# A change to a kernel

A Trainium2 kernel in Tile for eight cores. Each change is traced through the code before it is run; then its result is given, and at the end why.

## The inputs

From the reference program:

~~~python
D_MODEL = 1024
BATCH = 1
SEQ = 512
DEPTH = 2
N_MIXERS = 2
N_HEADS = 16
HEAD_DIM = D_MODEL // N_HEADS
Q_BLOCK = 128
SSM_GROUP = 16
N_GROUPS = D_MODEL // SSM_GROUP
STATE = 64
D_FF = ((8 * D_MODEL // 3 + 127) // 128) * 128
CONV_W = 3
N_ATTN = (DEPTH + 1) // 2
N_SSM = DEPTH // 2
EPS = 1e-6
DT_MIN = 1e-3
DT_MAX = 1e-1
kernel_name = "hybrid_stickbreak_s5_convffn_adaln"
_drawn_inputs = setup_float32
def setup_float32(seed: int = 0) -> dict:
    key = jax.random.key(0)
    ks = iter(jax.random.split(key, 40))
    nrm = lambda shape, std: jax.random.normal(next(ks), shape, jnp.float32) * std
    D, G, P, H, F = D_MODEL, N_GROUPS, STATE, SSM_GROUP, D_FF
    n_idx = jnp.arange(P, dtype=jnp.float32)
    inp = {}
    inp["x"] = nrm((BATCH, SEQ, D), 1.0)
    inp["c"] = nrm((BATCH, D), 1.0)
    inp["norm_mix"] = 1.0 + nrm((DEPTH, D), 0.02)
    inp["norm_ffn"] = 1.0 + nrm((DEPTH, D), 0.02)
    inp["w_mod"] = nrm((DEPTH, D, 6 * D), 0.5 * D ** -0.5)
    inp["b_mod"] = nrm((DEPTH, 6 * D), 0.02)
    inp["w_qkv"] = nrm((N_ATTN, D, 3 * D), D ** -0.5)
    inp["w_o_attn"] = nrm((N_ATTN, D, D), D ** -0.5)
    inp["w_in_ssm"] = nrm((N_SSM, D, D), D ** -0.5)
    inp["a_re"] = -0.5 + nrm((N_SSM, G, P), 0.01)
    inp["a_im"] = math.pi * n_idx + nrm((N_SSM, G, P), 0.01)
    inp["log_dt"] = jax.random.uniform(next(ks), (N_SSM, G), jnp.float32,
                                       math.log(DT_MIN), math.log(DT_MAX))
    inp["b_re"] = nrm((N_SSM, G, P, H), (2 * H) ** -0.5)
    inp["b_im"] = nrm((N_SSM, G, P, H), (2 * H) ** -0.5)
    inp["c_re"] = nrm((N_SSM, G, H, P), (2 * P) ** -0.5 * 4.0)
    inp["c_im"] = nrm((N_SSM, G, H, P), (2 * P) ** -0.5 * 4.0)
    inp["d_skip"] = nrm((N_SSM, D), 1.0)
    inp["w_glu"] = nrm((N_SSM, D, D), D ** -0.5)
    inp["b_glu"] = nrm((N_SSM, D), 0.02)
    inp["w_o_ssm"] = nrm((N_SSM, D, D), D ** -0.5)
    inp["w_up"] = nrm((DEPTH, D, 2 * F), D ** -0.5)
    inp["conv_w"] = nrm((DEPTH, CONV_W, 2 * F), CONV_W ** -0.5)
    inp["conv_b"] = nrm((DEPTH, 2 * F), 0.02)
    inp["w_down"] = nrm((DEPTH, F, D), F ** -0.5)
    inp["norm_out"] = 1.0 + nrm((D,), 0.02)
    inp["w_fin"] = nrm((D, 2 * D), 0.5 * D ** -0.5)
    inp["b_fin"] = nrm((2 * D,), 0.02)
    return inp
def setup_float32(seed=0):
    import zlib
    import numpy as np
    out = dict(_drawn_inputs(seed))
    spreads = {}
    factors = {'norm_mix': 8.0,
     'norm_ffn': 7.087,
     'a_re': 64.0,
     'b_im': 2.688,
     'c_im': 2.677,
     'b_glu': 64.0,
     'conv_b': 7.45,
     'norm_out': 8.333,
     'b_re': 2.978,
     'c_re': 2.949,
     'b_fin': 2.902}
    for name, (base, spread) in spreads.items():
        noise = np.random.default_rng([zlib.crc32(name.encode()), seed]).standard_normal(out[name].shape)
        drawn = base * np.exp(spread * noise) if base else spread * noise
        out[name] = __import__('jax').numpy.asarray(drawn.astype(out[name].dtype))
    for name, factor in factors.items():
        out[name] = (out[name] * factor).astype(out[name].dtype)
    return out
def setup_inputs():
    return {k: jnp.asarray(v).astype(jnp.bfloat16) for k, v in setup_float32(0).items()}
~~~

## The kernel

This version passes the check below. Parts that the changes do not touch are left out, as marked.

~~~python
import contextlib
import math
import concourse.bass as bass
from concourse import mybir
F32 = mybir.dt.float32
BF16 = mybir.dt.bfloat16
I32 = mybir.dt.int32
ALU = mybir.AluOpType
ACTF = mybir.ActivationFunctionType
AX = mybir.AxisListType
CORES = ("core_a", "core_b", "hbm")
GROUPS = [list(range(8))]
EPS = 1e-6
MAGIC = 12582912.0
FT = (128, 128, 96)
HT = 256
def input_shard_spec():
    return {
# ... lines 19 to 21 left out
        "w_o_attn": (None, None, CORES),
        "w_in_ssm": (None, None, CORES),
        "w_glu": (None, None, CORES),
        "w_o_ssm": (None, None, CORES),
# ... lines 26 to 34 left out
        "w_down": (None, CORES, None),
    }
def kernel(tc, ins, outs):
    nc = tc.nc
# ... lines 39 to 48 stand in the diff
        gpool = es.enter_context(tc.sbuf_pool(name="gath", bufs=5))
        pp = es.enter_context(tc.psum_pool(name="psum", bufs=3))
        pb = es.enter_context(tc.psum_pool(name="psumb", bufs=1))
        pz = es.enter_context(tc.psum_pool(name="psumz", bufs=2))
        def ps(shape=(128, 512), dt=F32):
            return pp.tile(list(shape), dt, name="ps", tag="ps")
        def psb(shape=(128, 512), dt=F32):
            return pb.tile(list(shape), dt, name="psb", tag="psb")
        def zt(shape=(128, 2, 512)):
            return pz.tile(list(shape), F32, name="zt", tag="zt")
        def ct(shape, dt, name):
            return cp.tile(list(shape), dt, name=name)
# ... lines 61 to 70 left out
        def exchange(dst, src, stream, **kw):
            with tc.collective(replica_groups=GROUPS, shared_outs=[dst], sems=1, stream=stream) as cc:
                inc = cc.remote_dma_broadcast_einops(dst, src, remote_sem=cc.sems[0], **kw)
# ... lines 74 to 79 left out
        S.dma_start(out=c_nat[:], in_=ins["c"].rearrange("o p -> p o"))
        wm = [None, None]
        wm[0] = cp.tile([128, 6144], BF16, name="wm0", tag="w12", bufs=1)
        S.dma_start(out=wm[0][:, 0:2048], in_=ins["w_mod"][0][:, 0:2048])
# ... lines 84 to 96 left out
        A.dma_start(out=bnat[:], in_=ins["b_mod"].rearrange("l (t p) -> (l t) p", p=128))
        A.dma_start(out=vecs[0:16, :], in_=ins["norm_mix"].rearrange("l (k p) -> (l k) p", p=128))
        A.dma_start(out=vecs[16:32, :], in_=ins["norm_ffn"].rearrange("l (k p) -> (l k) p", p=128))
        idf = ct([128, 128], F32, "idf")
        G.memset(idf[:], 0.0)
        G.affine_select(out=idf[:], in_=idf[:], compare_op=ALU.not_equal, fill=1.0, base=0,
                        pattern=[[-1, 128]], channel_multiplier=1)
        idb = ct([128, 128], BF16, "idb")
# ... lines 105 to 110 left out
        G.affine_select(out=ntri[:], in_=nones[:], compare_op=ALU.is_gt, fill=0.0, base=0,
                        pattern=[[-1, 128]], channel_multiplier=1)
        msk = ct([128, 128], BF16, "msk")
        G.affine_select(out=msk[:], in_=ones[:], compare_op=ALU.is_gt, fill=0.0, base=0,
                        pattern=[[1, 128]], channel_multiplier=-1)
# ... lines 116 to 124 left out
        vec1 = ct([26, 128], BF16, "vec1")
        vecA = ct([8, 128], BF16, "vecA")
        G.dma_start(out=ldt[:], in_=ins["log_dt"][0].rearrange("(p g) -> p g", g=2))
        G.dma_start(out=vecA[0:4, :], in_=ins["a_re"][0].rearrange("(p g) s -> p (g s)", g=2))
        G.dma_start(out=vecA[4:8, :], in_=ins["a_im"][0].rearrange("(p g) s -> p (g s)", g=2))
# ... lines 130 to 132 left out
        V.scalar_tensor_tensor(cact[:], cth[:], 1.0, c_nat[:], ALU.add, ALU.mult)
# ... lines 134 to 136 left out
        V.tensor_tensor(c2[:, 1:2], cact[:], c2[:, 0:1], ALU.subtract)
        def gemv(segs, nt, name, stream, alloc):
            p = alloc([128, nt, 2])
            T = 0
            for (w, n) in segs:
                for i in range(n):
                    mm(p[:, T, :], w[:, 128 * i:128 * i + 128], c2[:])
                    T += 1
            m = ct([128, nt], F32, name)
            V.tensor_reduce(m[:], p[:], AX.X, ALU.add)
            gates[name] = m
            r = wt([128, 8, 64], F32, "modr", bufs=1)
            allgather(r[:, :, 0:nt], m[:], stream)
# ... lines 150 to 156 stand in the diff
        after(w_qkv[0:1, 0, 2, 0:1], gates["mA"])
        load_qkv(2)
        b_nat = [ct([128, 4, 16], BF16, f"b_nat{i}") for i in range(2)]
        c_natm = [ct([128, 2, 64], BF16, f"c_natm{i}") for i in range(2)]
        cwn = ct([8, 2, 352], BF16, "cwn")
        for gv in range(2):
            after(cwn[0:1, gv, 0:1], gates["mA"])
            G.dma_start(out=cwn[0:6, gv, :], in_=ins["conv_w"].rearrange("l t f -> (l t) f")[:, bass.ds(pid * 352 + 2816 * gv, 352)])
            G.dma_start(out=cwn[6:8, gv, :], in_=ins["conv_b"][:, bass.ds(pid * 352 + 2816 * gv, 352)])
        for i, (bn, cn) in enumerate((("b_re", "c_re"), ("b_im", "c_im"))):
            after(b_nat[i][0:1, 0, 0:1], gates["mA"])
            G.dma_start(out=b_nat[i][:], in_=ins[bn][0].rearrange("(p g) s h -> p (g s) h", g=2).rearrange("p q h -> q p h"))
            after(c_natm[i][0:1, 0, 0:1], gates["mA"])
            G.dma_start(out=c_natm[i][:], in_=ins[cn][0].rearrange("g h s -> (g h) s").unsqueeze(1).broadcast_to([128, 2, 64]))
        after(x_nat[1][0:1, 0, 0:1], gates["mA"])
        load_x(1)
        S.dma_start(out=vec1[0:8, :], in_=ins["norm_out"].rearrange("(k p) -> k p", p=128))
        S.dma_start(out=vec1[8:9, :], in_=ins["b_glu"][:, :])
        S.dma_start(out=vec1[9:10, :], in_=ins["d_skip"][:, :])
        S.dma_start(out=vec1[10:26, :], in_=ins["b_fin"].rearrange("(t p) -> t p", p=128))
        after(wm[0][0:1, 2048:2049], MA)
        S.dma_start(out=wm[0][:, 2048:6144], in_=ins["w_mod"][0][:, 2048:6144])
        wsq = {nm: ct([128, 8, 128], BF16, nm) for nm in ("w_o_attn", "w_in_ssm", "w_glu", "w_o_ssm")}
        w_up, w_down = [None, None], [None, None]
        def load_sq(nm):
            after(wsq[nm][0:1, 0, 0:1], MA)
            S.dma_start(out=wsq[nm][:], in_=ins[nm][0].rearrange("(k p) c -> p k c", p=128))
        def load_ffn(l, g):
            w_up[l] = cp.tile([128, 8, 2, 352], BF16, name=f"w_up{l}", tag=("w12b", "w12")[l], bufs=1)
            w_down[l] = cp.tile([128, 3, 1024], BF16, name=f"w_down{l}", tag="w6", bufs=2)
            for gv in range(2):
                after(w_up[l][0:1, 0, gv, 0:1], g)
                S.dma_start(out=w_up[l][:, :, gv, :],
                            in_=ins["w_up"][l].rearrange("(k p) c -> p k c", p=128)[:, :, bass.ds(pid * 352 + 2816 * gv, 352)])
            after(w_down[l][0:1, 0, 0:1], g)
            S.dma_start(out=w_down[l][:, 0:2, :], in_=ins["w_down"][l][0:256, :].rearrange("(k p) c -> p k c", p=128))
            after(w_down[l][0:1, 2, 0:1], g)
            S.dma_start(out=w_down[l][0:96, 2, :], in_=ins["w_down"][l][256:352, :])
        load_sq("w_o_attn")
        load_ffn(0, MA)
        wm[1] = cp.tile([128, 6144], BF16, name="wm1", tag="w12", bufs=1)
        wfin = ct([128, 2048], BF16, "wfin")
        def tvec(src, n, name):
            p = psb([128, n], BF16)
            nc.tensor.transpose(p[:], src[:], idb[0:n, 0:n])
            o = ct([128, n], F32, name)
            V.tensor_copy(o[:], p[:])
            return o
        vT = tvec(vecs, 32, "vT")
# ... lines 206 to 220 left out
        def rbc(r):
            hl = wt([128, 2, 2], BF16, "rhl")
            V.tensor_copy(hl[:, :, 0], r[:])
            V.tensor_tensor(hl[:, :, 1], r[:], hl[:, :, 0], ALU.subtract)
            p = ps([128, HT])
            for t in range(2):
                for i in range(2):
                    mm(p[:, 128 * t:128 * t + 128], hl[:, t, i:i + 1].broadcast_to([128, 128]), idb[:],
                       start=(i == 0), stop=(i == 1))
            R = wt([128, HT], F32, "Rb", bufs=3)
            A.activation(R[:], p[:], ACTF.Copy)
            return R
        xT = [ct([128, 8, HT], BF16, f"xT{h}") for h in range(2)]
        r0 = [None, None]
        R0 = [None, None]
        def xprep(h):
            for k2 in range(4):
                tp = ps([128, 2, HT], BF16)
                for k in range(2):
                    for t in range(2):
                        nc.tensor.transpose(tp[:, k, 128 * t:128 * t + 128],
                                            x_nat[h][:, t, 128 * (2 * k2 + k):128 * (2 * k2 + k) + 128], idb[:])
                V.tensor_copy(xT[h][:, 2 * k2:2 * k2 + 2, :], tp[:])
            ss0 = wt([128, 2], F32, "ss0")
            for t in range(2):
                sj = wt([128, 1024], BF16, "sqj", bufs=1)
                A.activation(sj[:], x_nat[h][:, t, :], ACTF.Square, accum_out=ss0[:, t:t + 1])
# ... lines 248 to 254 stand in the diff
            return o
        def modvec(M, t0, b0, name):
            o = ct([128, 8], F32, name)
            b = bT[:, b0:b0 + 8] if b0 < 96 else vT1[:, b0 - 86:b0 - 78]
            V.tensor_tensor(o[:], M[:, t0:t0 + 8], b, ALU.add)
            return o
        def scalevec(M, t0, b0, g, name):
            o = modvec(M, t0, b0, name)
            V.scalar_tensor_tensor(o[:], o[:], 1.0, g, ALU.add, ALU.mult)
            return o
        def bfvec(v, name):
            o = ct([128, 8], BF16, name)
            V.tensor_copy(o[:], v[:])
            return o
# ... lines 269 to 274 stand in the diff
            src = w_qkv[:, k, 0:2, :].rearrange("p a c -> p (a c)")
            gates["wa"] = A.activation(wq2[k // 4][:, k % 4, 0, :], src, ACTF.Copy, scale=s0[:, k:k + 1])
            V.scalar_tensor_tensor(wq2[k // 4][:, k % 4, 1, :], src, s0[:, k:k + 1], wq2[k // 4][:, k % 4, 0, :], ALU.mult, ALU.subtract)
            gates["w"] = V.tensor_scalar(wv1[:, k, :], w_qkv[:, k, 2, :], s0[:, k:k + 1], None, ALU.mult)
        vTA = tvec(vecA, 8, "vTA")
        ldx = ct([4, 128], BF16, "ldx")
        V.tensor_copy(ldx[:].rearrange("p (g s) -> p g s", g=2), ldt[:].unsqueeze(2).broadcast_to([4, 2, 64]))
        lps = psb([128, 4], BF16)
        nc.tensor.transpose(lps[:], ldx[:], idb[0:4, 0:4])
        dt = ct([128, 4], F32, "dt")
        A.activation(dt[:], lps[:], ACTF.Exp)
        with tc.issue_after(gates["w"].ins):
# ... lines 287 to 358 left out
            for i in range(2):
                cps2 = psb([128, 4, 2, 16], BF16)
                nc.tensor.transpose(cps2[:].rearrange("p a b c -> p (a b c)"), c_natm[i][:].rearrange("p a b -> p (a b)"), idb[:])
# ... lines 362 to 365 left out
            with tc.issue_after(gates["sin"].ins):
                A.preload_act_table_set("softplus")
        qk = [[ct([128, 2, HT], BF16, f"qk{h}{i}") for i in range(2)] for h in range(2)]
        vb = [ct([128, 2, 128], BF16, f"vb{h}") for h in range(2)]
        shp = ps([128, 132])
        for i in range(2):
            for k in range(8):
                mm(shp[:, 128 + i:129 + i], w_qkv[:, k, i, :], sh0[:, k:k + 1], start=(k == 0), stop=(k == 7))
        for k in range(8):
# ... lines 375 to 382 stand in the diff
                for k in range(8):
                    mm(vp[:, t, :], xT[h][:, k, 128 * t:128 * t + 128], wv1[:, k, :], start=(k == 0), stop=(k == 7))
            qp = zt([128, 2, 512])
            for k in range(8):
                for i in range(2):
                    for hl in range(2):
# ... lines 389 to 411 stand in the diff
                for gv in range(2):
                    for tp_ in range(3):
                        sc = cwT[0:n, i, gv, 3 * l + tp_:3 * l + tp_ + 1]
                        V.tensor_scalar(diag[0:n, i, gv, tp_, 0:n], idb[0:n, 0:n], sc, None, ALU.mult)
            return diag
        def scores(h, kh):
            diag = h == kh
            z = zt()
            wd = 384 if diag else 512
            for hd in range(2):
                hs = slice(64 * hd, 64 * hd + 64)
                for kk in range(2):
                    q0 = 128 if (diag and kk == 1) else 0
                    for n, (a, b) in enumerate(((0, 0), (1, 0), (0, 1))):
                        mma(z[:, hd, 256 * kk:256 * kk + HT - q0], qk[kh][1][hs, a, 128 * kk:128 * kk + 128],
                            qk[h][0][hs, b, q0:HT], start=(kk == 0 and n == 0))
            sp = s4([128, 2, 512], F32, "sp")
            with tc.issue_after(gates["sin"].ins):
                A.activation(sp[:, :, 0:wd], z[:, :, 0:wd], ACTF.Softplus, scale=0.125)
            sb = wt([128, 2, 512], BF16, "spb", bufs=3)
            if diag:
                V.tensor_tensor(sb[:].rearrange("p h (b c) -> p h b c", b=2)[:, :, :, 0:128],
                                sp[:].rearrange("p h (b c) -> p h b c", b=2)[:, :, :, 0:128],
                                msk[:].unsqueeze(1).unsqueeze(1).broadcast_to([128, 2, 2, 128]), ALU.mult)
                V.tensor_copy(sb[:, :, 128:256], sp[:, :, 128:256])
            else:
                V.tensor_copy(sb[:, :, 0:wd], sp[:, :, 0:wd])
            return z, sp, sb, wd, diag
        def weights(grp, later):
            z, sp, sb, wd, diag = grp
            for hd in range(2):
                hi = slice(256, 384) if diag else slice(256, 512)
                c1 = slice(128, 256) if diag else slice(0, 256)
                mma(z[:, hd, hi], ntri[:], sb[:, hd, hi])
                mma(z[:, hd, 0:256], ntri[:], sb[:, hd, 0:256])
                mma(z[:, hd, c1], nones[:], sb[:, hd, hi])
                for lsb in later:
                    for kk in range(2):
                        mma(z[:, hd, 256 * kk:256 * kk + 256], nones[:], lsb[:, hd, 0:256])
# ... lines 451 to 457 stand in the diff
            return w
        def pv(o, w, kh, diag, first):
            for hd in range(2):
                hs = slice(64 * hd, 64 * hd + 64)
                mma(o[hs, 0:HT], vb[kh][:, 0, hs], w[:, hd, 0:256], start=first)
                if diag:
                    mma(o[hs, 128:HT], vb[kh][:, 1, hs], w[:, hd, 256:384])
                else:
                    mma(o[hs, 0:HT], vb[kh][:, 1, hs], w[:, hd, 256:512])
        streams = ("A", "B")
        o_all = []
        def o_send(h, o):
            oT = wt([128, HT], BF16, "oT")
            gates["oT"] = A.activation(oT[:], o[:], ACTF.Copy)
# ... lines 472 to 507 stand in the diff
                gates["proj"] = mm(p[:], w[:, k, :], src[:, k, 0:HT], start=(k == 0), stop=(k == 7))
            return p
        def sumsq(x, pay):
            sq = wt([128, HT], BF16, "sq")
            gates["sq"] = A.activation(sq[:], x[:], ACTF.Square)
            sp_ = ps([128, 2])
            for t in range(2):
                gates["ssmm"] = mm(sp_[:, t:t + 1], sq[:, 128 * t:128 * t + 128], ones[:, 0:1])
            gates["pay"] = V.tensor_copy(pay[:, HT:HT + 4].bitcast(F32), sp_[:])
        def gather_norm(pay, h):
            allp = gat()
            allgather(allp[:].bitcast(I32), pay[:].bitcast(I32), streams[h])
# ... lines 520 to 532 stand in the diff
            pad = ct([128, 3, 2], F32, name + "_pad")
            for i, n in enumerate(FT):
                pq = psb([128, 2])
                for gv in range(2):
                    for k in range(8):
                        mm(pq[0:n, gv:gv + 1], w_up[l][:, k, gv, 128 * i:128 * i + n], shv_[:, k:k + 1],
                           start=(k == 0), stop=(k == 7))
                V.tensor_scalar(pad[0:n, i, :], pq[0:n, :], -1.0, None, ALU.mult)
                for gv in range(2):
                    V.scalar_tensor_tensor(bias[0:n, i, gv:gv + 1], pq[0:n, gv:gv + 1], wsum[0:n, i, gv, l:l + 1],
# ... lines 543 to 549 stand in the diff
            R = None
            us = []
            def up(i):
                nonlocal R
                n = FT[i]
                p = ps([128, 2, HT])
                for gv in range(2):
                    for k in range(8):
                        mm(p[0:n, gv, :], w_up[l][:, k, gv, 128 * i:128 * i + n], allp[:, k, 0:HT], start=(k == 0), stop=(k == 7))
                if R is None:
                    R = rbc(r)
                u = wt([128, 2, HT + 2], BF16, f"u{i}", bufs=2)
                if h == 0:
                    V.tensor_copy(u[0:n, :, 0:2], pad[0:n, i, :].unsqueeze(2).broadcast_to([n, 2, 2]))
                else:
                    V.tensor_copy(u[0:n, :, 0:2], halo[(l, i)][0:n, :, HT:HT + 2])
                V.tensor_tensor(u[0:n, :, 2:HT + 2], p[0:n, :, :], R[0:n, :].unsqueeze(1).broadcast_to([n, 2, HT]), ALU.mult)
                halo[(l, i)] = u
                us.append(u)
            def conv(i):
                n = FT[i]
                p = ps([128, 2, HT])
                for gv in range(2):
# ... lines 573 to 590 stand in the diff
                for o in range(4):
                    for i, n in enumerate(FT):
                        mm(p[:, o, :], w_down[l][0:n, i, 128 * (4 * o2 + o):128 * (4 * o2 + o) + 128], act[0:n, i, :],
                           start=(i == 0), stop=(i == 2))
                if o2 == 0:
                    A.activation(dsend[:, 0:4, :], p[:], ACTF.Copy)
                else:
                    A.activation(dsend[:, 4:6, :], p[:, 0:2, :], ACTF.Copy)
# ... lines 599 to 605 stand in the diff
                mm(p[:], idb[:], drecv[:, k, 0:HT], start=(k == 0), stop=(k == 7))
# ... lines 607 to 625 stand in the diff
        for (dst, m, n0, neg) in ((aB, bb, 0, False), (CA, cc_, 1, True)):
            arb = ar[:, :, n0:n0 + 8].rearrange("p a n -> p n a").unsqueeze(3).broadcast_to(sh4)
# ... lines 628 to 634 stand in the diff
                    E.tensor_tensor(ta[:], arb, (m0b, m1b)[ri], ALU.mult)
                    E.tensor_tensor(tb[:], aib, (m1b, m0b)[ri], ALU.mult)
                    if ri == 0:
                        E.tensor_tensor(ta[:], ta[:], tb[:], ALU.subtract)
                    elif neg:
                        V.scalar_tensor_tensor(ta[:], ta[:], -1.0, tb[:], ALU.mult, ALU.subtract)
                    else:
                        E.tensor_tensor(ta[:], ta[:], tb[:], ALU.add)
# ... lines 643 to 649 stand in the diff
            for j2 in range(4):
                tp = psb([128, 4, 128], BF16)
                for a in range(2):
                    for ri in range(2):
                        nc.tensor.transpose(tp[:, a * 2 + ri, :], aBv[:, ri, 7 - (2 * j2 + a), :], idb[:])
                A.activation(vB[:, 2 * j2:2 * j2 + 2, :, :].rearrange("p a b c -> p (a b c)"),
                             tp[:].rearrange("p a c -> p (a c)"), ACTF.Copy)
            Kbd = ct([128, 8, 128], BF16, "Kbd")
            G.memset(Kbd[:], 0.0)
            kps = psb([128, 8, 32])
            for tau in range(8):
                for p in range(4):
                    for ri in range(2):
                        mm(kps[32 * p:32 * p + 32, tau, :], aBv[:, ri, tau, 32 * p:32 * p + 32], cpadb[:, ri, p, :],
                           start=(ri == 0), stop=(ri == 1), skip_group_check=True)
# ... lines 665 to 676 stand in the diff
        V.tensor_scalar(g11[:], g11[:], 0.5, None, ALU.mult)
        s1f = own(scalevec(M1, 32, 80, vT[:, 24:32], "s1fa"), "s1f")
        sh1f = bfvec(modvec(M1, 24, 72, "sh1fa"), "sh1f")
        g21 = own(modvec(M1, 40, 88, "g21a"), "g21")
        sf = own(scalevec(M1, 56, 104, vT1[:, 0:8], "sfa"), "sf")
# ... lines 682 to 695 stand in the diff
            up_ = proj_own(wsq["w_in_ssm"], hall)
            R = rbc(r)
            ut = wt([128, HT], F32, "ut")
            V.tensor_tensor(ut[:], up_[:], R[:], ALU.mult)
# ... lines 700 to 720 stand in the diff
            V.tensor_tensor(t1[:], t1[:], t2[:], ALU.add)
            if h:
                carry = wt([128, 4, 2], F32, "carry")
                V.tensor_tensor(carry[:], prev["Z"][:, :, :, 31], mag[:, :, 8:9].broadcast_to([128, 4, 2]), ALU.mult)
                V.tensor_tensor(t1[:, :, :, 0], t1[:, :, :, 0], carry[:], ALU.add)
            Z = wt([128, 4, 2, 32], F32, "Z")
            fl = "p a r c -> p (a r c)"
            V.tensor_tensor_scan(Z[:].rearrange(fl), dec[:].rearrange(fl), t1[:].rearrange(fl), 0.0, ALU.mult, ALU.add)
            Sb = wt([128, 4, 2, 33], BF16, "Sb")
            if h:
                V.tensor_copy(Sb[:, :, :, 0:1], prev["S"][:, :, :, 32:33])
            else:
                V.memset(Sb[:, :, :, 0:1], 0.0)
            V.tensor_tensor(t1[:], Z[:], rcos[:, :, :, cs], ALU.mult)
            for ri in range(2):
# ... lines 736 to 785 stand in the diff
            tp = ps([128, HT])
            for t in range(2):
                nc.tensor.transpose(tp[:, 128 * t:128 * t + 128], xf[:, 128 * t:128 * t + 128], idf[:])
# ... lines 789 to 796 stand in the diff
            ofin = s4([128, 2, 1024], BF16, "ofin")
            for t in range(2):
                V.scalar_tensor_tensor(
                    ofin[:, t, :].rearrange("p (r c) -> p r c", r=8), fall[:, :, 128 * t:128 * t + 128], rf[:, t:t + 1],
                    shb[:].rearrange("p (r c) -> p r c", r=8), ALU.mult, ALU.add)
                S.dma_start(out=out[0].rearrange("(t p) d -> p t d", p=128)[:, 2 * h + t, :], in_=ofin[:, t, :])
~~~

## The check

Each version is built for the chip and then run in the instruction-level simulator with its race detector on. The run must end, and the outputs must be finite and agree with the reference within bounds. A version can fail by a data race, a semaphore race, a deadlock, NaN or inf, wrong values, a read of memory that it has not written, or a refusal by the build. The simulator fills memory that was never written with NaN and refuses most reads of bytes that still belong to an earlier tile. Tile gives a tile its slot at its first write; tiles of one tag take their slots in the order in which the code first writes them, while other ready work may be reordered; a deadlock over slots is found when the kernel is built.

## Change 1, to the kernel above

~~~diff
--- before.py
+++ after.py
@@ -39,10 +39,14 @@
     out = outs[0]
     pid = nc.partition_id()
     V, A, G, S = nc.vector, nc.scalar, nc.gpsimd, nc.sync
+    gates = {}
+    def chain():
+        return tc.issue_after(gates["pe"].ins)
     def mm(o, l, r, start=True, stop=True, **kw):
-        return nc.tensor.matmul(o, l, r, start=start, stop=stop, **kw)
+        gates["pe"] = nc.tensor.matmul(o, l, r, start=start, stop=stop, **kw)
+        return gates["pe"]
     def mma(o, l, r, start=False):
-        nc.tensor.matmul(o, l, r, start=start, stop=True, skip_group_check=True)
+        gates["pe"] = nc.tensor.matmul(o, l, r, start=start, stop=True, skip_group_check=True)
     with contextlib.ExitStack() as es:
         cp = es.enter_context(tc.sbuf_pool(name="const", bufs=1))
         wp = es.enter_context(tc.sbuf_pool(name="work", bufs=2))
@@ -150,7 +154,6 @@
             M = ct([128, nt], F32, name + "g")
             gates[name + "r"] = V.tensor_reduce(M[:], r[:, :, 0:nt].rearrange("p r t -> p t r"), AX.X, ALU.add)
             return M
-        gates = {}
         def after(t, g):
             V.tensor_copy(t, g[0:1, 0:1])
         MA = gemv([(wm[0][:, 0:2048], 16)], 16, "mA", "M", ps)
@@ -248,7 +251,6 @@
             r = rstd(ss0[:], 2, "r0")
             r0[h] = ct([128, 2], F32, f"r0{h}")
             V.tensor_copy(r0[h][:], r[:])
-            R0[h] = rbc(r0[h])
         def own(v, name):
             o = ct([128, 1], F32, name)
             V.tensor_copy(o[:], v[:, bass.ds(pid, 1)])
@@ -269,6 +271,7 @@
         s0 = scalevec(MA, 8, 8, vT[:, 0:8], "s0")
         sh0 = bfvec(modvec(MA, 0, 0, "sh0f32"), "sh0")
         xprep(0)
+        R0[0] = rbc(r0[0])
         wq2 = [e5([128, 4, 2, 256], BF16, f"wq2{i}") for i in range(2)]
         wv1 = ct([128, 8, 128], BF16, "wv1")
         for k in range(8):
@@ -375,8 +378,6 @@
             mm(shp[:, 0:128], sh0[:, k:k + 1].broadcast_to([128, 128]), w_qkv[:, k, 2, :], start=(k == 0), stop=(k == 7))
         shv = ct([128, 130], F32, "shv")
         V.tensor_copy(shv[:], shp[:, 0:130])
-        with tc.issue_after(gates["w"].ins):
-            xprep(1)
         def qkv(h):
             vp = ps([128, 2, 128])
             for t in range(2):
@@ -389,23 +390,13 @@
                         mm(qp[:, i, 0:HT], wq2[k // 4][:, k % 4, hl, 128 * i:128 * i + 128], xT[h][:, k, :],
                            start=(k == 0 and hl == 0), stop=(k == 7 and hl == 1))
             t_ = wt([128, 2, HT], F32, "qkt", bufs=1)
-            V.tensor_tensor(t_[:], qp[:, :, 0:HT], R0[h][:].unsqueeze(1).broadcast_to([128, 2, HT]), ALU.mult)
+            gates["qkt"] = V.tensor_tensor(t_[:], qp[:, :, 0:HT], R0[h][:].unsqueeze(1).broadcast_to([128, 2, HT]), ALU.mult)
             for i in (1, 0):
                 b = shv[:, 128 + i:129 + i]
                 A.activation(qk[h][i][:, 0, :], t_[:, i, :], ACTF.Identity, bias=b)
-                V.scalar_tensor_tensor(qk[h][i][:, 1, :], t_[:, i, :], b, qk[h][i][:, 0, :], ALU.add, ALU.subtract)
+                gates["qklo"] = V.scalar_tensor_tensor(qk[h][i][:, 1, :], t_[:, i, :], b, qk[h][i][:, 0, :], ALU.add, ALU.subtract)
             for t in range(2):
                 V.scalar_tensor_tensor(vb[h][:, t, :], vp[:, t, :], r0[h][:, t:t + 1], shv[:, 0:128], ALU.mult, ALU.add)
-        with tc.issue_after(gates["w"].ins):
-            cwT = ct([128, 3, 2, 8], F32, "cwT")
-            for i, n in enumerate(FT):
-                cpt = psb([128, 2, 8], BF16)
-                for gv in range(2):
-                    nc.tensor.transpose(cpt[0:n, gv, :], cwn[:, gv, 128 * i:128 * i + n], idb[0:8, 0:8])
-                V.tensor_copy(cwT[0:n, i, :, :], cpt[0:n, :, :])
-            wsum = ct([128, 3, 2, 2], F32, "wsum")
-            for i, n in enumerate(FT):
-                V.tensor_reduce(wsum[0:n, i, :, :], cwT[0:n, i, :, 0:6].rearrange("p g (l t) -> p g l t", t=3), AX.X, ALU.add)
         def conv_diag(l):
             diag = e5([128, 3, 2, 3, 128], BF16, f"f{l}_diag")
             for i, n in enumerate(FT):
@@ -451,7 +442,7 @@
                         mma(z[:, hd, 256 * kk + 128:256 * kk + 256], nones[:], lsb[:, hd, 256:384])
             gates["att"] = V.scalar_tensor_tensor(sp[:, :, 0:wd], z[:, :, 0:wd], 0.125, sp[:, :, 0:wd], ALU.mult, ALU.subtract)
             w = wt([128, 2, 512], BF16, "wexp")
-            A.activation(w[:, :, 0:wd], sp[:, :, 0:wd], ACTF.Exp)
+            gates["exp"] = A.activation(w[:, :, 0:wd], sp[:, :, 0:wd], ACTF.Exp)
             if diag:
                 wv = w[:].rearrange("p h (b c) -> p h b c", b=2)[:, :, :, 0:128]
                 V.tensor_tensor(wv, wv, msk[:].unsqueeze(1).unsqueeze(1).broadcast_to([128, 2, 2, 128]), ALU.mult)
@@ -472,36 +463,6 @@
             g = gat()
             allgather(g[:, :, 0:HT], oT[:], streams[h])
             o_all.append(g)
-        qkv(0)
-        MB = gemv([(wm[0][:, 2048:6144], 32)], 32, "mB", "M", psb)
-        after(wm[1][0:1, 0:1], gates["mB"])
-        for i in range(3):
-            S.dma_start(out=wm[1][:, 2048 * i:2048 * i + 2048], in_=ins["w_mod"][1][:, 2048 * i:2048 * i + 2048])
-        after(wfin[0:1, 0:1], gates["mB"])
-        S.dma_start(out=wfin[:], in_=ins["w_fin"][:, :])
-        for nm in ("w_in_ssm", "w_glu", "w_o_ssm"):
-            load_sq(nm)
-        gA = scores(0, 0)
-        wA = weights(gA, [])
-        oA = ps([128, HT])
-        pv(oA, wA, 0, True, True)
-        o_send(0, oA)
-        with tc.issue_after(gates["w"].ins):
-            diag0 = conv_diag(0)
-            vT1 = tvec(vec1, 26, "vT1")
-        qkv(1)
-        gB1 = scores(1, 1)
-        gB0 = scores(1, 0)
-        wB1 = weights(gB1, [])
-        oB = ps([128, HT])
-        pv(oB, wB1, 1, True, True)
-        wB0 = weights(gB0, [gB1[2]])
-        pv(oB, wB0, 0, False, False)
-        o_send(1, oB)
-        g10 = own(modvec(MB, 0, 16, "g10a"), "g10")
-        s0f = own(scalevec(MB, 16, 32, vT[:, 16:24], "s0fa"), "s0f")
-        sh0f = bfvec(modvec(MB, 8, 24, "sh0fa"), "sh0f")
-        g20 = own(modvec(MB, 24, 40, "g20a"), "g20")
         def proj_own(w, src):
             p = ps([128, HT])
             for k in range(8):
@@ -520,13 +481,10 @@
             ssr = wt([128, 2], F32, "ssr")
             V.tensor_reduce(ssr[:], allp[:, :, HT:HT + 4].bitcast(F32).rearrange("p r t -> p t r"), AX.X, ALU.add)
             return allp, rstd(ssr[:], 2, "r")
-        def norm_send(x, s, h, tab):
+        def norm_send(x, s, h):
             pay = wt([128, HT + 4], BF16, "pay")
             V.tensor_scalar(pay[:, 0:HT], x[:], s[:, 0:1], None, ALU.mult)
             sumsq(x, pay)
-            if h == 0:
-                with tc.issue_after(gates["sq"].ins):
-                    A.preload_act_table_set(tab)
             return gather_norm(pay, h)
         def ffn_prep(l, shv_, name, diag):
             bias = ct([128, 3, 2], F32, name + "_bias")
@@ -543,7 +501,7 @@
                                            cwT[0:n, i, gv, 6 + l:7 + l], ALU.mult, ALU.add)
             return diag, bias, pad
         halo = {}
-        def ffn(l, ns, prep, h, mid=None, u0=None):
+        def ffn(l, ns, prep, h):
             diag, bias, pad = prep
             allp, r = ns
             act = wt([128, 3, HT], BF16, "act")
@@ -573,18 +531,19 @@
                     for tp_ in range(3):
                         mm(p[0:n, gv, :], diag[0:n, i, gv, tp_, 0:n], us[i][0:n, gv, tp_:tp_ + HT], start=(tp_ == 0), stop=(tp_ == 2))
                 sg = wt([128, HT], F32, "sg")
-                A.activation(sg[0:n, :], p[0:n, 0, :], ACTF.Silu, bias=bias[0:n, i, 0:1])
+                gates["sg"] = A.activation(sg[0:n, :], p[0:n, 0, :], ACTF.Silu, bias=bias[0:n, i, 0:1])
                 V.scalar_tensor_tensor(act[0:n, i, :], p[0:n, 1, :], bias[0:n, i, 1:2], sg[0:n, :], ALU.add, ALU.mult)
             up(0)
-            if u0:
-                u0(us[0][:, 0, :])
+            gates["u0"] = us[0]
+            yield
             up(1)
+            yield
             conv(0)
+            yield
             up(2)
             conv(1)
             conv(2)
-            if mid:
-                mid()
+            yield
             dsend = s4([128, 8, HT], BF16, "dsend")
             for o2 in range(2):
                 p = zt([128, 4, HT])
@@ -599,7 +558,7 @@
                     V.tensor_copy(dsend[:, 6:8, :], p[:, 2:4, :])
             drecv = gat()
             alltoall(drecv[:, :, 0:HT], dsend[:], streams[h])
-            return drecv
+            dr.append(drecv)
         def ffn_end(drecv, x, g2):
             p = ps([128, HT])
             for k in range(8):
@@ -607,19 +566,70 @@
             xn = wt([128, HT], F32, "xres", bufs=6)
             V.scalar_tensor_tensor(xn[:], p[:], g2[:, 0:1], x[:], ALU.mult, ALU.add)
             return xn
-        prep0 = ffn_prep(0, sh0f, "f0", diag0)
-        x1, ns = [], []
-        for h in range(2):
+        x1, ns, x2, ns2, dr = [], [], [], [], []
+        def stage_x1(h):
             xown = wt([128, HT], F32, "xown")
             V.tensor_copy(xown[:], xT[h][:, bass.ds(pid, 1), :].rearrange("p a f -> p (a f)"))
-            yp = proj_own(wsq["w_o_attn"], o_all[h])
+            with chain():
+                yp = proj_own(wsq["w_o_attn"], o_all[h])
             x = wt([128, HT], F32, "xres", bufs=6)
             V.scalar_tensor_tensor(x[:], yp[:], g10[:, 0:1], xown[:], ALU.mult, ALU.add)
             x1.append(x)
-            ns.append(norm_send(x, s0f, h, "silu_and_others"))
-            if h == 0:
-                M1 = gemv([(wm[1], 48), (wfin, 16)], 64, "m1", "M", psb)
-        projB = gates["ssmm"]
+            ns.append(norm_send(x, s0f, h))
+        def end0():
+            h = len(x2)
+            with chain():
+                x2.append(ffn_end(dr[h], x1[h], g20))
+            ns2.append(norm_send(x2[h], s1, h))
+        qkv(0)
+        MB = gemv([(wm[0][:, 2048:6144], 32)], 32, "mB", "M", psb)
+        after(wm[1][0:1, 0:1], gates["mB"])
+        for i in range(3):
+            S.dma_start(out=wm[1][:, 2048 * i:2048 * i + 2048], in_=ins["w_mod"][1][:, 2048 * i:2048 * i + 2048])
+        after(wfin[0:1, 0:1], gates["mB"])
+        S.dma_start(out=wfin[:], in_=ins["w_fin"][:, :])
+        for nm in ("w_in_ssm", "w_glu", "w_o_ssm"):
+            load_sq(nm)
+        with tc.issue_after(gates["qklo"].ins):
+            xprep(1)
+        gA = scores(0, 0)
+        with tc.issue_after(gates["qkt"].ins):
+            cwT = ct([128, 3, 2, 8], F32, "cwT")
+            for i, n in enumerate(FT):
+                cpt = psb([128, 2, 8], BF16)
+                for gv in range(2):
+                    nc.tensor.transpose(cpt[0:n, gv, :], cwn[:, gv, 128 * i:128 * i + n], idb[0:8, 0:8])
+                V.tensor_copy(cwT[0:n, i, :, :], cpt[0:n, :, :])
+            wsum = ct([128, 3, 2, 2], F32, "wsum")
+            for i, n in enumerate(FT):
+                V.tensor_reduce(wsum[0:n, i, :, :], cwT[0:n, i, :, 0:6].rearrange("p g (l t) -> p g l t", t=3), AX.X, ALU.add)
+        g10 = own(modvec(MB, 0, 16, "g10a"), "g10")
+        s0f = own(scalevec(MB, 16, 32, vT[:, 16:24], "s0fa"), "s0f")
+        sh0f = bfvec(modvec(MB, 8, 24, "sh0fa"), "sh0f")
+        g20 = own(modvec(MB, 24, 40, "g20a"), "g20")
+        wA = weights(gA, [])
+        R0[1] = rbc(r0[1])
+        oA = ps([128, HT])
+        pv(oA, wA, 0, True, True)
+        o_send(0, oA)
+        with tc.issue_after(gates["att"].ins):
+            diag0 = conv_diag(0)
+            vT1 = tvec(vec1, 26, "vT1")
+        qkv(1)
+        gB1 = scores(1, 1)
+        gB0 = scores(1, 0)
+        wB1 = weights(gB1, [])
+        stage_x1(0)
+        oB = ps([128, HT])
+        with tc.issue_after(gates["proj"].ins):
+            wB0 = weights(gB0, [gB1[2]])
+            pv(oB, wB1, 1, True, True)
+            pv(oB, wB0, 0, False, False)
+        with tc.issue_after(gates["exp"].ins):
+            A.preload_act_table_set("silu_and_others")
+        o_send(1, oB)
+        gtiny = ct([1, 1], F32, "gtiny")
+        gpool_gate = G.tensor_copy(gtiny[:], MB[0:1, 0:1])
         aB = e5([128, 2, 8, 4, 2, 16], BF16, "aB")
         CA = e5([128, 2, 8, 4, 2, 16], BF16, "CA")
         sh4 = [128, 8, 4, 16]
@@ -628,7 +638,7 @@
             aib = ai[:, :, n0:n0 + 8].rearrange("p a n -> p n a").unsqueeze(3).broadcast_to(sh4)
             m0b = m[0][:].unsqueeze(1).broadcast_to(sh4)
             m1b = m[1][:].unsqueeze(1).broadcast_to(sh4)
-            with tc.issue_after(gates["pay"].ins), tc.issue_after(gates["sq"].ins):
+            with tc.issue_after(gates["att"].ins), tc.issue_after(gates["exp"].ins), tc.issue_after(gpool_gate.ins):
                 E = V if neg else G
                 for ri in range(2):
                     ta, tb = sst(sh4, F32, "ta"), sst(sh4, F32, "tb")
@@ -643,7 +653,18 @@
                     for g in range(2):
                         A.activation(dst[:, ri, :, :, g, :].rearrange("p n a h -> p (n a) h"),
                                      ta[:].rearrange("p n a h -> p (n a) h"), ACTF.Copy, scale=mk2[:, 0, g, 0:1])
-        with tc.issue_after(projB.ins):
+        prep0 = ffn_prep(0, sh0f, "f0", diag0)
+        fA = ffn(0, ns[0], prep0, 0)
+        def step(f):
+            with chain():
+                next(f, None)
+        step(fA)
+        M1 = gemv([(wm[1], 48), (wfin, 16)], 64, "m1", "M", psb)
+        load_ffn(1, gates["u0"][:, 0, 10:20])
+        step(fA)
+        stage_x1(1)
+        step(fA)
+        with chain():
             aBv = aB[:].rearrange("p r n a g h -> p r n (a g h)")
             CAv = CA[:].rearrange("p r n a g h -> p r n (a g h)")
             vB = e5([128, 8, 2, 128], BF16, "vB")
@@ -665,12 +686,7 @@
             for p in range(4):
                 V.tensor_copy(Kbd[32 * p:32 * p + 32, :, 32 * p:32 * p + 32], kps[32 * p:32 * p + 32, :, :])
             gates["K"] = V.scalar_tensor_tensor(Kbd[:, 0, :], idf[:], vT1[:, 9:10], Kbd[:, 0, :], ALU.mult, ALU.add)
-        x2, ns2, dr = [], [], []
-        def end0():
-            h = len(x2)
-            x2.append(ffn_end(dr[h], x1[h], g20))
-            ns2.append(norm_send(x2[h], s1, h, "gelu_apprx_tanh_and_others"))
-        dr.append(ffn(0, ns[0], prep0, 0, u0=lambda u: load_ffn(1, u)))
+        step(fA)
         s1 = own(scalevec(M1, 8, 56, vT[:, 8:16], "s1a"), "s1")
         sh1 = bfvec(modvec(M1, 0, 48, "sh1a"), "sh1")
         g11 = own(modvec(M1, 16, 64, "g11a"), "g11")
@@ -682,14 +698,23 @@
         shf = modvec(M1, 48, 96, "shf")
         bgl = ct([128, 1], F32, "bgl")
         V.tensor_scalar(bgl[:], vT1[:, 8:9], 0.5, None, ALU.mult)
+        step(fA)
         with tc.issue_after(gates["K"].ins):
             diag1 = conv_diag(1)
-        dr.append(ffn(0, ns[1], prep0, 1, end0))
+        fB = ffn(0, ns[1], prep0, 1)
+        step(fB)
+        step(fB)
         sup = psb([128, 1])
         for k in range(8):
             mm(sup[:], wsq["w_in_ssm"][:, k, :], sh1[:, k:k + 1], start=(k == 0), stop=(k == 7))
         ub = ct([128, 1], F32, "ub")
         V.tensor_copy(ub[:], sup[:])
+        step(fB)
+        end0()
+        step(fB)
+        with tc.issue_after(gates["sg"].ins):
+            A.preload_act_table_set("gelu_apprx_tanh_and_others")
+        step(fB)
         prev = {}
         def ssm(h):
             hall, r = ns2[h]
@@ -700,21 +725,23 @@
             u = wt([128, HT], BF16, "u")
             A.activation(u[:].rearrange("p (j c) -> p c j", j=8), ut[:].rearrange("p (c j) -> p c j", j=8),
                          ACTF.Identity, bias=ub[:, 0:1])
-            vz = [zt([128, 2, 512]) for _ in range(2)]
+            yield
+            vz = zt([128, 2, 512])
             for j in range(8):
                 for ri in range(2):
                     for p in range(4):
-                        mma(vz[p // 2][:, p % 2, 32 * ri:32 * ri + 32], vB[32 * p:32 * p + 32, j, ri, :],
-                            u[32 * p:32 * p + 32, 32 * j:32 * j + 32], start=(j == 0 and ri == 0))
-            yps = ps([128, HT])
+                        c0 = 64 * (p // 2) + 32 * ri
+                        mma(vz[:, p % 2, c0:c0 + 32], vB[32 * p:32 * p + 32, j, ri, :],
+                            u[32 * p:32 * p + 32, 32 * j:32 * j + 32], start=(j == 0 and ri == 0 and p < 2))
+            yps = vz[:, 0, 128:128 + HT]
             for tau in range(8):
-                mma(yps[:, 32 * tau:HT], Kbd[:, tau, :], u[:, 0:HT - 32 * tau], start=(tau == 0))
+                mma(yps[:, 32 * tau:HT], Kbd[:, tau, :], u[:, 0:HT - 32 * tau])
             cs = slice(32 * h, 32 * h + 32)
             t1 = wt([128, 4, 2, 32], F32, "t1")
             t2 = wt([128, 4, 2, 32], F32, "t2")
             for q in range(2):
                 ql = slice(2 * q, 2 * q + 2)
-                Vv = vz[q][:, :, 0:64].rearrange("p a (r c) -> p a r c", r=2)
+                Vv = vz[:, :, 64 * q:64 * q + 64].rearrange("p a (r c) -> p a r c", r=2)
                 V.tensor_tensor(t1[:, ql], Vv, rcos[:, ql, :, cs], ALU.mult)
                 for ri in range(2):
                     V.tensor_tensor(t2[:, ql, ri, :], Vv[:, :, 1 - ri, :], rsin[:, ql, ri, cs], ALU.mult)
@@ -736,50 +763,59 @@
                 V.tensor_tensor(t2[:, :, ri, :], Z[:, :, 1 - ri, :], rsin[:, :, ri, cs], ALU.mult)
             V.tensor_tensor(Sb[:, :, :, 1:33], t1[:], t2[:], ALU.subtract)
             prev["Z"], prev["S"] = Z, Sb
+            yield
             for j in range(8):
                 for ri in range(2):
                     for p in range(4):
                         mma(yps[32 * p:32 * p + 32, 32 * j:32 * j + 32], CAv[:, ri, j, 32 * p:32 * p + 32], Sb[:, p, ri, 0:32])
             zb = wt([128, HT], BF16, "zb")
-            A.activation(zb[:], yps[:], ACTF.Gelu_apprx_tanh)
+            A.activation(zb[:], yps, ACTF.Gelu_apprx_tanh)
             z_all = gat()
             allgather(z_all[:, :, 0:HT], zb[:], streams[h])
-            return zb, z_all
-        def glu(h, zb, z_all):
+            zz.append((zb, z_all))
+        def glu(h):
+            zb, z_all = zz[h]
             gp = proj_own(wsq["w_glu"], z_all)
             th = wt([128, HT], F32, "th")
-            A.activation(th[:], gp[:], ACTF.Tanh, bias=bgl[:, 0:1], scale=0.5)
+            gates["th"] = A.activation(th[:], gp[:], ACTF.Tanh, bias=bgl[:, 0:1], scale=0.5)
             gb = wt([128, HT], BF16, "gb")
             V.scalar_tensor_tensor(gb[:], th[:], 1.0, zb[:], ALU.add, ALU.mult)
             g_all = gat()
             allgather(g_all[:, :, 0:HT], gb[:], streams[h])
-            return g_all
+            gg.append(g_all)
         def ssm_out(h, g_all):
             yp2 = proj_own(wsq["w_o_ssm"], g_all)
             x3 = wt([128, HT], F32, "xres", bufs=6)
             V.scalar_tensor_tensor(x3[:].rearrange("p (c j) -> p c j", j=8), yp2[:].rearrange("p (j c) -> p c j", j=8), g11[:, 0:1],
                                    x2[h][:].rearrange("p (c j) -> p c j", j=8), ALU.mult, ALU.add)
             return x3
-        zz = [ssm(0)]
+        zz, gg, x3, ns3 = [], [], [], []
+        def stage_x3(h):
+            with chain():
+                x3.append(ssm_out(h, gg[h]))
+            ns3.append(norm_send(x3[h], s1f, h))
+        sA = ssm(0)
+        step(sA)
+        step(sA)
         end0()
-        zz.append(ssm(1))
-        prep1 = ffn_prep(1, sh1f, "f1", diag1)
-        gg = [glu(h, *zz[h]) for h in range(2)]
-        x3, ns = [], []
-        for h in range(2):
-            x3.append(ssm_out(h, gg[h]))
-            ns.append(norm_send(x3[h], s1f, h, "silu_and_others"))
-        shb = ct([128, 1024], F32, "shb")
-        for hh in range(2):
-            p = ps()
-            for k in range(4):
-                kk = hh * 4 + k
-                mm(p[:, 128 * k:128 * k + 128], shf[:, kk:kk + 1].broadcast_to([128, 128]), idf[:])
-            A.activation(shb[:, 512 * hh:512 * hh + 512], p[:], ACTF.Copy)
+        step(sA)
+        sB = ssm(1)
+        step(sB)
+        with chain():
+            glu(0)
+        step(sB)
+        stage_x3(0)
+        step(sB)
+        with chain():
+            prep1 = ffn_prep(1, sh1f, "f1", diag1)
+            glu(1)
+        with tc.issue_after(gates["th"].ins):
+            A.preload_act_table_set("silu_and_others")
         dr, fin = [], []
         def end1():
             h = len(fin)
-            x4 = ffn_end(dr[h], x3[h], g21)
+            with chain():
+                x4 = ffn_end(dr[h], x3[h], g21)
             xf = wt([128, HT], F32, "xf")
             V.tensor_scalar(xf[:], x4[:], sf[:, 0:1], None, ALU.mult)
             fpay = wt([128, HT + 4], BF16, "pay")
@@ -789,8 +825,25 @@
             V.tensor_copy(fpay[:, 0:HT], tp[:])
             sumsq(x4, fpay)
             fin.append(gather_norm(fpay, h))
-        dr.append(ffn(1, ns[0], prep1, 0))
-        dr.append(ffn(1, ns[1], prep1, 1, end1))
+        fA = ffn(1, ns3[0], prep1, 0)
+        step(fA)
+        step(fA)
+        stage_x3(1)
+        for _ in range(3):
+            step(fA)
+        shb = ct([128, 1024], F32, "shb")
+        for hh in range(2):
+            p = ps()
+            for k in range(4):
+                kk = hh * 4 + k
+                mm(p[:, 128 * k:128 * k + 128], shf[:, kk:kk + 1].broadcast_to([128, 128]), idf[:])
+            A.activation(shb[:, 512 * hh:512 * hh + 512], p[:], ACTF.Copy)
+        fB = ffn(1, ns3[1], prep1, 1)
+        for _ in range(3):
+            step(fB)
+        end1()
+        step(fB)
+        step(fB)
         end1()
         for h in range(2):
             fall, rf = fin[h]
~~~

### Trace

1. Hunks in order.
 - `gates` moves to the top; `mm`/`mma` record `gates["pe"]`; `chain()` is an ordering block behind the last PE instruction.
 - `gates = {}` after `gemv` is removed; `R0[h] = rbc(...)` leaves `xprep` and becomes `R0[0]`, later `R0[1]` (tags ps, rhl, Rb).
 - `xprep(1)`, `cwT`, `wsum` move later; gates qkt, qklo, exp, sg, th are added.
 - The attention sequence is interleaved with `stage_x1`; `norm_send` loses its table argument.
 - `ffn` and `ssm` become generators driven by `step`; `drecv`, `zz`, `gg` become appended lists (tags ps, psb, zt, gat, w12, w6).
 - aB/CA gain new gates and `gtiny`.
 - `ssm` replaces two `zt` tiles by one, and places `yps` in it at columns 128 to 383 of bank 0.
 - The second layer and the tail are re-interleaved.

2. Are all names bound before use? `gates["mA"]` is stored inside `gemv` after the early `gates = {}`. `chain()` first runs in `stage_x1(0)`, long after matmuls. `gates["proj"]` is written in `proj_own`, called by `stage_x1(0)` before `issue_after(gates["proj"].ins)`. `gates["exp"]`, `["att"]` come from `weights`, `["sg"]` from `conv`, `["th"]` from `glu(1)`. `g10`, `s0f`, `sh0f`, `g20` are made before `stage_x1(0)`. All bound.

3. Generator counts for `ffn`: yields follow up(0), up(1), conv(0), conv(2); a fifth `next` runs the down projection and `dr.append(drecv)`. fA gets steps 1, 2, 3, then 4 after Kbd, then 5 after `bgl`, so dr[0] exists. fB gets 1, 2, 3, then `end0()` with h = 0 reads dr[0], x1[0], and `s1`, already made. Steps 4 and 5 append dr[1]. The second `end0()` has h = 1. Closed.

4. Halo: fA up(0), up(1), up(2) run in steps 1, 2, 4, all before fB step 1. Each `u{i}` tag has 2 slots: fA's and fB's. fB reads `halo[(l, i)]` before overwriting the key. In layer 1 fA takes 2 + 3 steps before fB. The closure reads `dr` at call time, after `dr, fin = [], []`, so layer 1 appends to the new list. Closed.

5. `ssm`: sA step 1 makes u, step 2 the recurrence, `end0()` supplies ns2[1], step 3 appends zz[0]. sB step 1; `glu(0)` reads zz[0]; sB step 2 reads `prev` from sA; `stage_x3(0)` reads gg[0]; sB step 3 appends zz[1]; `glu(1)`. x3 and ns3 grow in order, and `stage_x3(1)` follows `glu(1)`. Closed.

6. Gather slots, 5: o0, ns0, o1, ns1, dr0 fill them; dr1 takes o0's slot, already read by `proj_own` in `stage_x1(0)`; ns2[0] takes ns0's, read by fA's up(2) earlier in the trace. No holder waits on a later holder.

7. Tag w12, one slot: wm0, wm1, w_up1. `load_ffn(1, gates["u0"][:, 0, 10:20])` follows the M1 gemv, wm1's last reader. `after` copies `g[0:1, 0:1]` of a [128, 10] slice written by up(0). Legal and written.

8. PSUM: ps 3 banks, psb 1, zt 2 tiles of 2 banks: 8. With qkv(1) done, gB1 and gB0 hold both zt tiles; `stage_x1(0)` needs only ps, then oB takes one ps. In ssm, one zt tile is held across `end0()`, which uses ps. No slot cycle is seen.

9. R0[1]: `r0[1]` is written by `xprep(1)` before `rbc(r0[1])`, and read in `qkv(1)`. Rb has 3 buffers. `G.tensor_copy(gtiny, MB[0:1,0:1])` is SBUF to SBUF, legal on GpSimd. Every `issue_after` points back in the trace, so it adds no cycle by itself.

10. has_written in the new `vz`: start is set for j = 0, ri = 0, p < 2. p = 0 clears bank 0 on all four quadrants (output is 128 partitions), p = 1 clears bank 1. p = 2 writes c0 = 64 to 95 of bank 0 with clear bits and overwrites. Kbd tau = 0 writes columns 128 to 383, bits clear, and overwrites; later taus and CAv add. Columns end at 384 of 512. The flags are right if the writes land in order. Vector reads of vz and PE writes to the same bank are serialized by Tile within the tensor.

11. Are those PE writes ordered? Operands are `vB[32 * p:32 * p + 32, ...]` and `u[32 * p:32 * p + 32, ...]`: K = 32, so p selects row tile 0, 32, 64, 96. Before, `vz[p // 2][:, p % 2, ...]` gave p = 0, 1, 2, 3 four separate banks: one row tile per bank. After, the bank is `p % 2` of one tile:
 - j=0, ri=0: p=0 bank 0 columns 0-31, row tile 0; p=1 bank 1, row tile 32; p=2 bank 0 columns 64-95, row tile 64; p=3 bank 1 columns 64-95, row tile 96.
 - j=0, ri=1: p=0 bank 0 columns 32-63, directly behind p=3; the same pairs repeat.
 - j=4, ri=1: p=0 and p=2 again in bank 0.
 - j=7, ri=1: p=2 and p=3 end the loop.
 So row tiles 0 and 64 both write bank 0, all four quadrants, with one N = 32 matmul between them; 32 and 96 likewise in bank 1. The Trainium skill's PSUM page states that different row tiles cannot access one bank at the same time, that software must synchronise them, and that such writes raise the collision error (at 4 or more fp32 columns; here 32). Disjoint columns do not help, since each bank is one RAM per partition.

12. Does anything close it? The TensorE page says row-tiled matmuls run concurrently, starting about 4 ns apart; completion in program order does not separate bank accesses. Tile gives two TensorE instructions only queue order, which is enough except across row tiles. No wait stands between p = 0 and p = 2, and `skip_group_check=True` concerns groups only. Compare `scores`: hd = 0 uses rows 0-63 with bank 0, hd = 1 rows 64-127 with bank 1, still split. `pv` and CAv use K = 128 with column tiles, which may share a bank. So the change breaks a separation kept elsewhere.

13. Weighing: names, step counts, slots and accumulation bits close. The unsynchronised row-tile writes into shared banks of `vz` occur for every j and ri in both halves, on every schedule. The forecast is a PSUM bank conflict, counted as a data race. The remaining doubt is whether the detector sees row-tile pairs; without that, the values would agree.

Verdict before the run: it fails with a data race (chance of passing: 30 in 100).

### Result

The version failed with a data race.

~~~text
concourse.bass_interp.WorkerRaceCondition: Worker process crashed during simulation: 1 (exit code 1), 2 (exit code 1), 3 (exit code 1), 4 (exit code 1), 5 (exit code 1), 7 (exit code 1), 8 (exit code 1)
Worker 1 raised bass_rust.PsumBankConflict: PSUM bank conflict (core 0): PE WRITE(zt_1628) and the earlier PE WRITE(zt_1628) both use PSUM bank 6, partitions 0-31, and nothing orders them: the earlier instruction is PE instruction #1452 and engine PE is only synchronized with PE instructions through #1450. PSUM collision: two Tensor Engine matmuls from different row tiles (stationary operands at SBUF partitions 0 and 64, tiling mode 32x128) write the same PSUM bank quadrant (partitions 0-127 and 0-127) without ordering. The PE array runs different row tiles of one tiling mode concurrently; on  [cut]
Prior Instruction I-1629 :  PE Matmult wait:S[Activation_88]>=59 out=[dt.float32@zt_1628_set:[[1024, 128], [1, 32]]] in=[dt.bfloat16@u_1626_set:[[256, 32], [1, 32]], dt.bfloat16@vB_1190_set:[[2048, 32], [1, 128]]] start_tensor_calc=True stop_tensor_calc=True tile_size=(32, 128) tile_position=(0, 0) ldweights=False  layer=timed_kernel
Current Instruction I-1631 :  PE Matmult out=[dt.float32@zt_1628_set+64:[[1024, 128], [1, 32]]] in=[dt.bfloat16@u_1626_set+16384:[[256, 32], [1, 32]], dt.bfloat16@vB_1190_set+131072:[[2048, 32], [1, 128]]] start_tensor_calc=False stop_tensor_calc=True tile_size=(32, 128) tile_position=(64, 0) ldweights=False  layer=timed_kernel
Prior Instruction Traceback:
File "kernel.py", line 799, in kernel
step(sA)
File "kernel.py", line 660, in step
next(f, None)
File "kernel.py", line 734, in ssm
mma(vz[:, p % 2, c0:c0 + 32], vB[32 * p:32 * p + 32, j, ri, :],
File "kernel.py", line 49, in mma
~~~

## Trying a fix

Step 11 found it. I-1629 is p = 0 (stationary at partition 0) and I-1631 is p = 2 (partition 64, offset 64); both write `zt_1628`, PSUM bank 6, while PE is synchronized only through #1450. The repair gives each row tile its own bank, so `vz` needs four.

~~~diff
--- before.py
+++ after.py
@@ -727,12 +727,11 @@
                          ACTF.Identity, bias=ub[:, 0:1])
             yield
-            vz = zt([128, 2, 512])
+            vz = [zt([128, 2, 512]) for _ in range(2)]
             for j in range(8):
                 for ri in range(2):
                     for p in range(4):
-                        c0 = 64 * (p // 2) + 32 * ri
-                        mma(vz[:, p % 2, c0:c0 + 32], vB[32 * p:32 * p + 32, j, ri, :],
-                            u[32 * p:32 * p + 32, 32 * j:32 * j + 32], start=(j == 0 and ri == 0 and p < 2))
-            yps = vz[:, 0, 128:128 + HT]
+                        mma(vz[p // 2][:, p % 2, 32 * ri:32 * ri + 32], vB[32 * p:32 * p + 32, j, ri, :],
+                            u[32 * p:32 * p + 32, 32 * j:32 * j + 32], start=(j == 0 and ri == 0))
+            yps = vz[0][:, 0, 128:128 + HT]
             for tau in range(8):
                 mma(yps[:, 32 * tau:HT], Kbd[:, tau, :], u[:, 0:HT - 32 * tau])
@@ -742,5 +741,5 @@
             for q in range(2):
                 ql = slice(2 * q, 2 * q + 2)
-                Vv = vz[:, :, 64 * q:64 * q + 64].rearrange("p a (r c) -> p a r c", r=2)
+                Vv = vz[q][:, :, 0:64].rearrange("p a (r c) -> p a r c", r=2)
                 V.tensor_tensor(t1[:, ql], Vv, rcos[:, ql, :, cs], ALU.mult)
                 for ri in range(2):
~~~

Each p now owns one bank, and its first write clears that bank. Both `zt` slots are held from the second to the third step of `ssm`, where `end0` and `stage_x3` take only `ps`, so no slot cycle appears. `yps` shares a bank only with p = 0, whose row tile also starts at partition 0, but in another tiling mode. That pair, and a fault hidden in the new interleaving, remain the risks. Chance of passing: 75 in 100.

The patched version passed the check.

The pass confirms that one bank per p removes the conflict, and that sharing p = 0's bank with `yps` is accepted; the patched version was not run on a chip. It cures the fault and gives up only the single-tile `vz`. "Both `zt` slots are held from the second to the third step" is false: `vz[1]` has its last read in the second step, and only `vz[0]` stays, through `yps`. No printed line needs the same repair.

## Why change 1 failed

The deciding rule is on the Trainium skill's PSUM page: two row tiles of one tiling mode may not write one bank × quadrant unsynchronised. Before the change, `vz[p // 2][:, p % 2, ...]` kept the four row tiles in four banks.

A chip would be harmed: the skill reports error 1004 for such writes at 4 or more fp32 columns, and these have 32.

The trace in hindsight. The forecast was right. Steps 11 and 12 decided it, and the result settles the doubt in step 13 whether the detector sees row-tile pairs. Step 6 is false in "dr1 takes o0's slot" and in "ns2[0] takes ns0's": `gat()` is called for o0, ns[0], o1, ns[1], dr[0], then `end0()` comes before fB's fifth step, so ns2[0] is the sixth and reuses o0's slot, and dr[1] is the seventh and reuses o1's. Both old tiles have their readers earlier in the code, so the conclusion of step 6 stands, and the patched version passed with that order unchanged. The deciding lines are all printed.

To carry over. When a change merges PSUM tiles or moves outputs between banks, list for each matmul with K below 128 the operands' start partition beside its bank: two different row tiles of one tiling mode in one bank × quadrant need a real wait or an explicit drain between them, whatever their columns.
